# A change to a kernel

A Trainium2 kernel in raw Bass. Each change is traced through the code before it is run; then its result is given, and at the end why.

## The inputs

From the reference program:

~~~python
D_MODEL = 1024
BATCH = 1
SEQ = 1024
DEPTH = 1
BRANCH_WIDTH = D_MODEL // 2
N_BRANCHES = 4
CHUNK = 64
CONV_WIDTH = 4
NORM_EPS = 1e-6
HGRN_HEADS = 4
HGRN_EXPAND = BRANCH_WIDTH // HGRN_HEADS
HGRN_FDIM = HGRN_HEADS * HGRN_EXPAND
HGRN_VDIM = BRANCH_WIDTH
HGRN_VHEAD = HGRN_VDIM // HGRN_HEADS
SSD_DINNER = BRANCH_WIDTH
SSD_HEADDIM = 64
SSD_HEADS = SSD_DINNER // SSD_HEADDIM
SSD_GROUPS = 2
SSD_HPG = SSD_HEADS // SSD_GROUPS
SSD_STATE = 64
SSD_CONV_DIM = SSD_DINNER + 2 * SSD_GROUPS * SSD_STATE
GLA_HEADS = 4
GLA_KDIM = BRANCH_WIDTH // 2
GLA_VDIM = BRANCH_WIDTH
GLA_HEAD_K = GLA_KDIM // GLA_HEADS
GLA_HEAD_V = GLA_VDIM // GLA_HEADS
GLA_GATE_RANK = 16
GLA_GATE_NORMALIZER = 16.0
LRU_WIDTH = BRANCH_WIDTH
LRU_BLOCKS = 8
LRU_BLOCK = LRU_WIDTH // LRU_BLOCKS
LRU_C = 8.0
D_FF = ((8 * D_MODEL // 3 + 255) // 256) * 256
D_IN = sum(IN_SPLITS)
F32 = jnp.float32
_first_inputs = first_inputs
_narrow_inputs = first_inputs
DEPTH_2 = 2
D_HEAD = 64
GRID_W = 64
def setup_inputs(seed=0):
    out = dict(first_inputs(seed))
    for name, value in second_inputs(seed + 1).items():
        if name != "x":
            out[name + "_2"] = value
    return out
def setup_inputs(seed=0):
    import zlib
    import numpy as np
    out = dict(_drawn_inputs(seed))
    spreads = {}
    factors = {'gla_gate_b': 3.336,
     'lru_ba': 8.0,
     'lru_bx': 5.877,
     'norm_e_2': 3.571,
     'gq_a_2': 8.0,
     'gk_a_2': 8.0,
     'rpb_a_2': 4.7,
     'gq_b_2': 8.0,
     'gk_b_2': 8.0,
     'g_cq_2': 8.0,
     'g_ckv_2': 7.996,
     'gq_c_2': 8.0,
     'gk_c_2': 8.0,
     'gq_d_2': 21.64,
     'lam_q1_2': 16.159,
     'lam_k1_2': 34.712,
     'lam_k2_2': 42.564,
     'gk_d_2': 8.0,
     'g_sub_d_2': 8.0}
    for name, (base, spread) in spreads.items():
        noise = np.random.default_rng([zlib.crc32(name.encode()), seed]).standard_normal(out[name].shape)
        drawn = base * np.exp(spread * noise) if base else spread * noise
        out[name] = __import__('jax').numpy.asarray(drawn.astype(out[name].dtype))
    for name, factor in factors.items():
        out[name] = (out[name] * factor).astype(out[name].dtype)
    return out
~~~

## The kernel

This version passes the check below. Parts that the changes do not touch are left out, as marked.

~~~python
from contextlib import ExitStack
import itertools
import math
import numpy as np
import concourse.bass as bass
from concourse import mybir
F32 = mybir.dt.float32
F32R = mybir.dt.float32r
I32 = mybir.dt.int32
ALU = mybir.AluOpType
ACT = mybir.ActivationFunctionType
AX = mybir.AxisListType
P = 128
D = 1024
L = 1024
KD = D // P
NT = L // P
EPS = 1e-6
HQ, HF, HI, HG = 0, 512, 1024, 1536
SZ, SX, SDT = 2048, 2560, 3328
GQ, GK, GV, GG, GLR = 3336, 3592, 3848, 4360, 4872
LX, LG, MG = 4888, 5400, 5912
# ... lines 23 to 48 left out
def build(nc, a):
    with ExitStack() as ctx:
# ... lines 51 to 57 left out
        XH = sb("XH", [P, KD, L], F32R)
        ACC = nc.alloc_sbuf_tensor_at("ACC", [P, KD, L], F32, offset=xh_at)
        XL = nc.alloc_sbuf_tensor_at("XL", [P, KD, L], F32R, offset=h_at)
# ... lines 61 to 64 left out
        WR = sb("WR", [P, 4, 8, P])
        WH = sb("WH", [P, 4, 8, P], F32R)
        WL = nc.alloc_sbuf_tensor_at("WL", [P, 4, 8, P], F32R, offset=w_at)
# ... lines 68 to 71 left out
        PS = [ctx.enter_context(nc.psum_tensor(f"ps{i}", [P, L], F32)) for i in range(4)]
# ... lines 73 to 75 left out
        s_dve_step = sem("dve_step")
# ... lines 77 to 85 left out
        s_wsplit = sem("wsplit")
# ... lines 87 to 102 left out
        s_ys = sem("ys")
# ... lines 104 to 120 left out
        gate_out = [sem("gate_out_even"), sem("gate_out_odd")]
# ... lines 122 to 152 left out
        filled = [ctx.enter_context(nc.semaphore(f"filled{i}")) for i in range(4)]
        freed = [ctx.enter_context(nc.semaphore(f"freed{i}")) for i in range(4)]
        w_in = [ctx.enter_context(nc.semaphore(f"w_in{i}")) for i in range(4)]
        def A(i):
            return AR[:, i, :]
# ... lines 158 to 177 left out
        splits = []
        nw = [0]
        nsplit = [0]
        def bank(name):
            return J[name] % 4
        def turn(name):
            return J[name] // 4 + 1
        GU = {}
# ... lines 186 to 188 left out
        KREADY = []
        GROUPS = [(0, 8), (8, 8), (16, 6)]
        RS = [A(23)[:, 544 + 16 * j:560 + 16 * j] for j in range(4)]
        CQ, CK = [8, 9, 4, 5], [10, 11, 6, 7]
# ... lines 193 to 200 stand in the diff
        def weave(main, side):
            main, side = iter(main), iter(side)
            for _ in main:
                next(side, None)
# ... lines 205 to 215 left out
        win, wbr, wout, wfi, wfo = a["w_in"][0], a["w_branch"][0], a["w_out"][0], a["w_ffn_in"][0], a["w_ffn_out"][0]
        wie, woe, wio, woo = a["w_in_e_2"][0], a["w_out_e_2"][0], a["w_in_o_2"][0], a["w_out_o_2"][0]
        wcq, wckv = a["w_cq_b_2"][0], a["w_ckv_b_2"][0]
        def cols(w, c0, m=P, k0=0, nk=8):
            return w[k0 * P:(k0 + nk) * P, c0:c0 + m].rearrange("(k p) c -> p k c", p=P)
        @block.tensor
        def _(pe):
            def opn(name):
                n = njobs[0]
                njobs[0] += 1
                assert name not in J, name
                J[name] = n
                return PS[n % 4], n
            def weight(src, n, m=P, kp=P, nk=8, dup=False):
                w = nw[0]
                nw[0] += 1
                loads.append((src, n, m, kp, nk, dup))
                return w
            def gemm(name, src, rhs, m=P, kp=P, nk=8, dup=False):
                pt, n = opn(name)
                pe.wait_ge(freed[n % 4], n // 4)
                w = weight(src, n, m, kp, nk, dup)
# ... lines 238 to 243 left out
            def two_after_norm(jobs, norm):
# ... lines 245 to 253 left out
                pe.wait_ge(s_wsplit, nsplit[0])
# ... lines 255 to 263 left out
                for k in range(KD):
                    pe.wait_ge(s_xlo[k % 2], t * (KD // 2) + k // 2 + 1)
                    for pt, n, slot in places:
                        for h in range(2):
                            mm = pe.matmul(pt[:, h * 512:h * 512 + 512], WH[:, slot, k, :],
                                           XL[:, k, h * 512:h * 512 + 512], start=False, stop=k == KD - 1,
# ... lines 270 to 272 left out
            def three(pt, slot, m):
                for h in range(2):
                    passes = [(k, WH, XH) for k in range(KD)] + [(k, WL, XH) for k in range(KD)] \
                        + [(k, WH, XL) for k in range(KD)]
                    for i, (k, wp, xp) in enumerate(passes):
                        mm = pe.matmul(pt[0:m, h * 512:h * 512 + 512], wp[:, slot, k, 0:m],
                                       xp[:, k, h * 512:h * 512 + 512], start=i == 0, stop=i == 3 * KD - 1)
                return mm
            def split_gemm(name, src, nk, hi, lo, ready=None):
                pt, n = opn(name)
                pe.wait_ge(freed[n % 4], n // 4)
                w = weight(src, n, P, P, nk)
                splits.append(("weight", w, P, nk))
                nsplit[0] += 1
                pe.wait_ge(s_wsplit, nsplit[0])
                passes = [(k, WH, hi) for k in range(nk)] + [(k, WL, hi) for k in range(nk)] \
                    + [(k, WH, lo) for k in range(nk)]
                for h in range(2):
                    for i, (k, wp, xp) in enumerate(passes):
                        if ready is not None and h == 0:
                            ready(i, k)
                        mm = pe.matmul(pt[:, h * 512:h * 512 + 512], wp[:, w % 4, k, :],
                                       xp(k)[:, h * 512:h * 512 + 512], start=i == 0, stop=i == 3 * nk - 1)
                mm.then_inc(filled[n % 4], 1)
            gates_done = [0]
            def mg():
                g = gates_done[0]
                gates_done[0] += 1
                xgemm(("mg", g), cols(win, MG + g * P))
            def xgemm(name, src, m=P, dup=False):
                pt, n = opn(name)
                pe.wait_ge(freed[n % 4], n // 4)
                w = weight(src, n, m, P, 8, dup)
                splits.append(("weight", w, m, 8))
# ... lines 307 to 312 stand in the diff
                for t in range(NT):
                    mm = pe.transpose(pt[:, t * P:t * P + P], src[:, t * P:t * P + P], IDENT)
                mm.then_inc(filled[n % 4], 1)
            def sums(name, kind, srcs, m=P):
                pt, n = opn(name)
                pe.wait_ge(freed[n % 4], n // 4)
                kinds = (kind,) * len(srcs) if isinstance(kind, str) else kind
                for i in range(4):
                    for j, s in enumerate(srcs):
# ... lines 322 to 329 left out
            def spread(name, roots, heads=1):
                spreads[0] += 1
                pe.wait_ge(s_newton, spreads[0])
                pt, n = opn(name)
# ... lines 334 to 386 left out
            banks = []
# ... lines 388 to 419 left out
            def gla_q(u):
                xgemm(("q", u), cols(win, HQ + u * P if u < 4 else GQ + (u - 4) * P))
            def gla_k(u):
                xgemm(("k", u), cols(win, HF + u * P if u < 4 else GK + (u - 4) * P))
# ... lines 424 to 459 left out
            gla_k(0)
            for u in range(6):
                nh = 1 if u < 4 else 2
                if u == 4:
                    xgemm(("glr",), cols(win, GLR, 16), m=16)
                    spread(("onb", 3, 0), A(22))
                if u < 4:
                    vc, gc = [HI + u * P], [HG + u * P]
                else:
# ... lines 469 to 471 left out
                    vc = [GV + (2 * w + hh) * P for hh in range(2)]
                    gc = [GG + (2 * w + hh) * P for hh in range(2)]
                dk = P // nh
                pe.wait_ge(freed[bank(("q", u))], turn(("q", u)))
                pe.wait_ge(freed[bank(("k", u))], turn(("k", u)))
                for l in range(-1, NLEV):
                    if l == 0 and u < 4:
                        mg()
                    if l >= 0:
# ... lines 481 to 504 stand in the diff
                        elif kind == "v":
                            xgemm(("v", u, hh), cols(win, vc[hh]))
                        else:
                            pe.wait_ge(freed[bank(("v", u, hh))], turn(("v", u, hh)))
                            transposes(("vt", u, hh), A(24))
# ... lines 510 to 516 stand in the diff
                    xgemm(("lx", 0), cols(win, LX))
                pe.wait_ge(freed[bank(("kdt", u))], turn(("kdt", u)))
                vtok = [A(25), A(13)]
                for hh in range(nh):
                    pe.wait_ge(freed[bank(("vt", u, hh))], turn(("vt", u, hh)))
                pt, n = opn(("U", u))
                pe.wait_ge(freed[n % 4], n // 4)
                for t in range(NT - 1):
                    for hh in range(nh):
                        c = slice(t * P, t * P + P)
# ... lines 527 to 534 stand in the diff
                    am = [A(23), A(12)][hh]
                    r = slice(hh * dk, hh * dk + dk)
                    if hh == 1:
                        spread(("onb", u, 0), A(22))
                    pt, n = opn(("o", u, hh))
                    pe.wait_ge(freed[n % 4], n // 4)
                    for t in range(NT):
                        c = slice(t * P, t * P + P)
                        mm = pe.matmul(pt[:, c], vtok[hh][:, c], am[:, c], start=True, stop=t == 0)
# ... lines 544 to 558 stand in the diff
            for f in range(4):
                if f < 3:
                    xgemm(("lx", f + 1), cols(win, LX + (f + 1) * P))
                if f == 0:
                    spread(("onb", 5, 1), A(22))
                    mg()
                pe.wait_ge(s_conv, 6 + f + 1)
                pe.wait_ge(s_bd_in, 64)
                for i, nm in enumerate(("lr", "li")):
                    pt, n = opn((nm, f))
# ... lines 569 to 573 left out
                if f < 3:
                    xgemm(("lg", f + 1), cols(win, LG + (f + 1) * P))
            def run(iters, jobs, first=None, ready={}):
# ... lines 577 to 581 left out
                for k, (ws, _) in enumerate(jobs):
                    for src, nk in ws:
                        body.append((src, n0 + k, nk))
                loads.append(("run", iters, nj, body))
                ns0 = nsplit[0]
                per = sum(rhs is None for _, rhs in jobs)
                if per:
                    splits.extend(("weight", w0 + i * nwt + at, P, 8) for i in range(iters)
                                  for at, (_, rhs) in enumerate(jobs) if rhs is None)
                nsplit[0] += per * iters
                njobs[0] += nj * iters
                nw[0] += nwt * iters
                with pe.Fori(0, iters) as i:
                    w, ns = w0, ns0
                    for k, (ws, rhs) in enumerate(jobs):
# ... lines 597 to 599 left out
                        if rhs is None:
                            ns += 1
                            pe.wait_ge(s_wsplit, i * per + ns)
# ... lines 603 to 608 left out
                        for src, nk in ws:
                            if k in ready:
                                pe.wait_ge(s_ys, ready[k])
# ... lines 612 to 738 left out
            def prep_c(h):
                p = h // 2
                if h % 2:
                    pe.wait_ge(freed[bank(("vc", p))], turn(("vc", p)))
# ... lines 743 to 754 left out
                if h % 2 == 0:
                    src = wckv.rearrange("k (h c) -> k h c", c=128)[:, 2 * p:2 * p + 2, 64:128]
# ... lines 757 to 775 left out
            def attend_windows(ready):
                nu = 32
                base = cnt["unit"]
                for s in range(nu + LAG + 1):
# ... lines 780 to 802 left out
                    if LAG + 1 <= s < nu + LAG + 1:
# ... lines 804 to 809 left out
                        for rr in range(2):
                            r = 2 * u + rr
                            r0 = min(max(r - 4, 0), 8)
                            vt = (A(12 + p % 2) if r0 % 2 == 0 else A(18 + p % 2))
# ... lines 814 to 983 left out
        def _(sp):
# ... lines 985 to 990 left out
            def load(w, src, m, kp, nk, dup):
                dst = WR[:, w % 4]
                if len(src.shape) == 2:
                    dst = dst[0:kp, 0, 0:m]
                elif src.shape[1] == 2 and src.shape[2] == 64:
                    dst = dst[:, 0, :].rearrange("p (h c) -> p h c", h=2)
                elif dup:
                    dst = dst.rearrange("p k (two c) -> p k two c", two=2)[:, 0:nk, 0, :]
                    sp.dma_start(dst, src).then_inc(s_half_in, 16)
                    dst = WR[:, w % 4].rearrange("p k (two c) -> p k two c", two=2)[:, 0:nk, 1, :]
                    sp.wait_ge(s_half_in, 16 * (dups[0] + 1))
                    dups[0] += 1
                else:
                    dst = dst[:, 0:nk, 0:m]
                sp.dma_start(dst, src).then_inc(w_in[w % 4], 16)
            dups = [0]
            w = 0
            for e in loads:
                if e[0] == "run":
                    _, iters, nj, body = e
                    nb = len(body)
                    def issue(i, kk, prev):
                        src, _, nk = body[kk]
                        wm, c0, ii, step, k0 = src(i)
# ... lines 1015 to 1034 left out
                elif e[0] == "gate":
                    g = e[1]
                    if g == 0:
                        sp.wait_ge(s_ys, 16)
                    sp.wait_ge(gate_out[g % 2], 16 * (g // 2 + 1))
# ... lines 1040 to 1043 left out
                else:
                    src, n, m, kp, nk, dup = e
# ... lines 1046 to 1052 left out
        def _(act):
            done = {}
            def tick(sem):
                done[sem.name] = done.get(sem.name, 0) + 1
                return done[sem.name]
# ... lines 1058 to 1063 left out
            def other(function):
                table[0] = ""
                return function
            def seeds(name, x, eps=epsc):
                logs()
                act.wait_ge(filled[bank(name)], turn(name))
                act.activation(x[:, 0:P], PS[bank(name)][:, 0:P], ACT.Ln, bias=eps).then_inc(s_act_step, 1)
                act.wait_ge(s_act_step, tick(s_act_step))
                act.activation(x[:, 0:P], x[:, 0:P], ACT.Exp, scale=-0.5).then_inc(s_seed, 1)
                act.wait_ge(s_seed, tick(s_seed))
# ... lines 1074 to 1087 left out
            def rms(i):
                seeds(("norm", i), A(25), eps2c if i == 3 else epsc)
                for k in range(KD):
                    act.wait_ge(s_normed, norm_turn(i) * KD + k + 1)
                    act.activation(XH[:, k, :], A(8 + k), ACT.Copy).then_inc(s_xhi, 1)
# ... lines 1093 to 1114 left out
            def ssd_silu(k):
                act.wait_ge(s_conv, k + 1)
                act.activation(A(8 + k), A(8 + k), other(ACT.Silu)).then_inc(s_ssd_silu, 1)
# ... lines 1118 to 1139 left out
            act.activation(A(1)[0:8, :], A(1)[0:8, :], other(ACT.Ln), bias=1.0).then_inc(s_dt_ln, 1)
# ... lines 1141 to 1160 left out
            def gate_store(slot):
                g = gates_at[0]
                gates_at[0] += 1
                act.wait_ge(filled[bank(("mg", g))], turn(("mg", g)))
                if g >= 1:
                    act.wait_ge(gate_out[(g - 1) % 2], 16 * ((g - 1) // 2 + 1))
                act.activation(A(slot), PS[bank(("mg", g))][:, :], other(ACT.Sigmoid)).then_inc(freed[bank(("mg", g))], 1)
                act.wait_ge(freed[bank(("mg", g))], turn(("mg", g)))
                act.dma_start(a["gates"][g], A(slot)).then_inc(gate_out[g % 2], 16)
            def gate_landed():
                g = gates_at[0] - 1
                act.wait_ge(gate_out[g % 2], 16 * (g // 2 + 1))
# ... lines 1173 to 1181 left out
            for fz in range(4):
# ... lines 1183 to 1185 left out
                if fz == 2:
                    act.wait_ge(s_ys, 2)
# ... lines 1188 to 1200 left out
            def lru_x(k):
# ... lines 1202 to 1204 left out
                act.activation(A(LX_RAW[k % 2]), PS[bank(("lx", k))][:, :], ACT.Copy)\
                    .then_inc(freed[bank(("lx", k))], 1)
                act.wait_ge(freed[bank(("lx", k))], turn(("lx", k)))
            def lru_gate(k):
                if k >= 2:
                    act.wait_ge(s_ys, 12 + k - 1)
                act.wait_ge(filled[bank(("lg", k))], turn(("lg", k)))
                act.activation(A(LX_GATE[k % 2]), PS[bank(("lg", k))][:, :], other(ACT.Gelu_apprx_tanh))\
                    .then_inc(freed[bank(("lg", k))], 1)
                act.wait_ge(freed[bank(("lg", k))], turn(("lg", k)))
            def block_diagonal():
                act.wait_ge(s_bd_zero, 1)
                bd = A(20).rearrange("p (i f c) -> p i f c", i=2, c=P)
                for i, w in enumerate((a["lru_wa"][0], a["lru_wx"][0])):
# ... lines 1219 to 1221 left out
            def gla_q(u):
                act.wait_ge(filled[bank(("q", u))], turn(("q", u)))
                act.activation(A(16), PS[bank(("q", u))][:, :], other(ACT.Silu) if u < 4 else ACT.Copy,
                               scale=1.0 if u < 4 else 0.125).then_inc(freed[bank(("q", u))], 1)
                act.wait_ge(freed[bank(("q", u))], turn(("q", u)))
            def gla_k(u):
                act.wait_ge(filled[bank(("k", u))], turn(("k", u)))
                t = PS[bank(("k", u))]
                if u < 4:
                    act.activation(A(17), t[:, :], other(ACT.Sigmoid), scale=-1.0).then_inc(s_act_step, 1)
                    act.wait_ge(s_act_step, tick(s_act_step))
                    act.activation(A(18), t[:, :], ACT.Copy)\
                        .then_inc(freed[bank(("k", u))], 1)
                else:
# ... lines 1236 to 1241 stand in the diff
            for u in range(6):
                nh = 1 if u < 4 else 2
                if u == 4:
                    act.wait_ge(filled[bank(("glr",))], turn(("glr",)))
                    act.activation(A(11)[0:16, :], PS[bank(("glr",))][0:16, :], ACT.Copy)\
# ... lines 1247 to 1258 left out
                act.activation(A(19), A(19), other(ACT.Ln), bias=1.0).then_inc(s_lnr, 1)
                act.wait_ge(s_lnr, tick(s_lnr))
                if 1 <= u < 4:
                    gate_store(9)
                for l in range(NLEV):
                    act.wait_ge(s_expo, u * NLEV + l + 1)
                    act.activation(A(XLEV[l % 3]), A(XLEV[l % 3]), ACT.Exp).then_inc(s_expd, 1)
# ... lines 1266 to 1293 stand in the diff
                    act.wait_ge(filled[bank(("o", u, hh))], turn(("o", u, hh)))
                    t = PS[bank(("o", u, hh))]
                    act.activation(A(24), t[:, :], ACT.Copy).then_inc(s_act_step, 1)
# ... lines 1297 to 1300 left out
                    if u < 4 or u == 4 and hh:
                        gla_q(u + 1)
                    elif hh:
# ... lines 1304 to 1312 stand in the diff
                    lru_x(k + 1)
                if k == 0:
                    gate_store(27)
                act.wait_ge(s_ys, 12 + k)
                act.wait_ge(filled[bank(("lr", k))], turn(("lr", k)))
                act.activation(A(18), PS[bank(("lr", k))][:, :], other(ACT.Sigmoid), bias=par("ba", k))\
# ... lines 1319 to 1321 left out
                act.activation(A(19), PS[bank(("li", k))][:, :], other(ACT.Sigmoid), bias=par("bx", k))\
# ... lines 1323 to 1325 left out
                act.activation(A(21), A(18), other(ACT.Tanh), scale=SM[:, 8 + k:9 + k]).then_inc(s_lru_q, 1)
# ... lines 1327 to 1330 left out
                act.activation(A(21), A(21), other(ACT.Sqrt), scale=2.0).then_inc(s_lru_q, 1)
# ... lines 1332 to 1334 left out
            while gates_at[0] < 32:
                gate_store(27 + gates_at[0] % 2)
            reload()
            for b in range(4):
                for k in range(4):
                    act.wait_ge(s_ys, 16)
# ... lines 1341 to 1343 left out
                    act.activation(R(16 + 4 * (b % 2) + k), A(4 * b + k), ACT.Copy).then_inc(s_yhi, 1)
                    act.wait_ge(s_yhi, tick(s_yhi))
            for i in range(KD):
                act.wait_ge(s_acc, 2 * KD + i + 1)
                act.activation(R(i), ACC[:, i, :], ACT.Copy).then_inc(s_mhi, 1)
# ... lines 1349 to 1352 left out
            def hidden_high(t, k):
                nu = J[("ffn_in", t // 8)] + 2 * k + 1
                act.wait_ge(freed[nu % 4], nu // 4 + 1)
                act.activation(R(k), A(26 + t % 2), ACT.Copy).then_inc(s_hidhi, 1)
                act.wait_ge(s_hidhi, tick(s_hidhi))
            for g, (t0, nt) in enumerate(GROUPS):
                for k in range(nt):
# ... lines 1360 to 1363 left out
                    act.activation(A(24 + k % 2), PS[ng % 4][:, :], other(ACT.Silu)).then_inc(freed[ng % 4], 1)
# ... lines 1365 to 1373 left out
            act.activation(A(24), PS[bank(("norm_fb",))][:, :], ACT.Copy).then_inc(freed[bank(("norm_fb",))], 1)
# ... lines 1375 to 1378 left out
            def rotated(dst, src, starts, half, landed=s_rot_in[0]):
                for r in starts:
                    act.dma_start(dst[r:r + half, :], src[r + half:r + 2 * half, :]).then_inc(landed, 16)
                    act.dma_start(dst[r + half:r + 2 * half, :], src[r:r + half, :]).then_inc(landed, 16)
            def raw(name, dst, sq, m=P, gain=1.0, turned=None):
                act.wait_ge(filled[bank(name)], turn(name))
                t = PS[bank(name)]
                act.activation(dst[0:m, :], t[0:m, :], ACT.Copy, scale=gain).then_inc(s_act_step, 1)
                act.wait_ge(s_act_step, tick(s_act_step))
                if turned is not None:
                    tmp, starts, half, landed = turned
# ... lines 1390 to 1411 left out
            def to_sbuf(name):
                act.wait_ge(filled[bank(name)], turn(name))
                act.activation(A(27), PS[bank(name)][:, :], ACT.Copy).then_inc(freed[bank(name)], 1)
                act.wait_ge(freed[bank(name)], turn(name))
            def to_tokens(name, dst):
                act.wait_ge(filled[bank(name)], turn(name))
                act.activation(dst, PS[bank(name)][:, :], ACT.Copy).then_inc(freed[bank(name)], 1)
# ... lines 1419 to 1450 left out
            def gate(name, dst):
                act.wait_ge(filled[bank(name)], turn(name))
                act.activation(dst, PS[bank(name)][:, :], other(ACT.Silu)).then_inc(freed[bank(name)], 1)
                act.wait_ge(freed[bank(name)], turn(name))
                logs()
            def prep_bkv():
# ... lines 1457 to 1463 left out
                for dst, src in ((A(11)[0:64], A(10)[64:128]), (A(11)[64:128], A(10)[64:128]),
                                 (A(10)[64:128], A(10)[0:64])):
                    act.activation(dst, src, ACT.Copy).then_inc(s_kdup, 1)
# ... lines 1467 to 1477 left out
            def prep_c0():
                tables(1)
                for j in range(2):
                    act.wait_ge(filled[bank(("cq", j))], turn(("cq", j)))
                    t = PS[bank(("cq", j))]
                    act.activation(A(18 + j), t[:, :], ACT.Copy).then_inc(s_act_step, 1)
# ... lines 1484 to 1497 left out
                act.activation(A(21)[64:96, :], A(21)[64:96, :], ACT.Copy, scale=PAR[64:96, c:c + 1]).then_inc(s_act_step, 1)
# ... lines 1499 to 1502 left out
                act.activation(A(9)[96:128, :], A(21)[64:96, :], ACT.Copy).then_inc(s_act_step, 1)
                act.wait_ge(s_act_step, tick(s_act_step))
                yield
            def prep_c(h):
# ... lines 1507 to 1521 left out
                act.activation(kt[0:64, :], t[0:64, :], ACT.Copy, scale=par("gkc", 0, 64)).then_inc(s_act_step, 1)
# ... lines 1523 to 1526 left out
                act.activation(kt[64:96, :], A(9)[96:128, :], ACT.Copy).then_inc(s_act_step, 1)
# ... lines 1528 to 1642 left out
            def high(k, last):
                act.wait_ge(freed[bank(last)], turn(last))
                act.activation(XH[:, k, :], A(k), ACT.Copy).then_inc(s_ehi, 1)
# ... lines 1646 to 1683 left out
            act.wait_ge(s_out_in, 16 * NT)
        @block.vector
        def _(v):
            done = {}
            def tick(sem):
                done[sem.name] = done.get(sem.name, 0) + 1
                return done[sem.name]
# ... lines 1691 to 1723 left out
            def norm(i, w):
# ... lines 1725 to 1732 left out
                for k in range(1, KD, 2):
                    v.wait_ge(s_xhi, t * KD + k + 1)
                    TT(XL[:, k, :], A(8 + k), XH[:, k, :], ALU.subtract).then_inc(s_xlo[1], 1)
# ... lines 1736 to 1751 left out
            def conv(src, dst, w, nf, fi, b):
                TS(dst, src, par(w, 3 * nf + fi), par(b, fi), ALU.mult, ALU.add).then_inc(s_dve_step, 1)
                v.wait_ge(s_dve_step, tick(s_dve_step))
                for s in (1, 2, 3):
                    STT(dst[:, s:L], src[:, 0:L - s], par(w, (3 - s) * nf + fi), dst[:, s:L], ALU.mult, ALU.add).then_inc((s_conv if s == 3 else s_dve_step), 1)
# ... lines 1757 to 1792 left out
            for k in range(4):
                v.wait_ge(filled[bank(("xt", k))], turn(("xt", k)))
                t = PS[bank(("xt", k))]
                for hh in range(2):
                    h = 2 * k + hh
                    o = xdt[:, :, h * 64:h * 64 + 64]
                    step = TT(o, tt(t[:, :])[:, :, hh * 64:hh * 64 + 64],
                          th(0)[:, :, h, :].to_broadcast([P, NT, 64]), ALU.mult)
                    if hh:
                        step.then_inc(freed[bank(("xt", k))], 1)
                        v.wait_ge(freed[bank(("xt", k))], turn(("xt", k)))
                    else:
                        step.then_inc(s_dve_step, 1)
                        v.wait_ge(s_dve_step, tick(s_dve_step))
                for hh in range(2):
                    h = 2 * k + hh
                    TT(xdd[:, :, h * 64:h * 64 + 64], xdt[:, :, h * 64:h * 64 + 64],
                          th(256)[:, :, h, :].to_broadcast([P, NT, 64]), ALU.mult).then_inc((s_xdt if hh else s_dve_step), 1)
# ... lines 1811 to 1849 left out
            for k in range(4):
# ... lines 1851 to 1859 left out
                if k % 2:
# ... lines 1861 to 1865 left out
                    for j in (k - 1, k):
                        STT(A(4 + j), A(8 + j), par("snw", j), rb[:, :], ALU.mult, ALU.mult).then_inc(s_ys, 1)
                        v.wait_ge(s_ys, tick(s_ys))
# ... lines 1869 to 1898 left out
            for u in range(6):
                nh = 1 if u < 4 else 2
# ... lines 1901 to 1906 left out
                if nh == 2:
                    TS(A(18), A(18), 1.0 / 16.0).then_inc(s_dve_step, 1)
                    v.wait_ge(s_dve_step, tick(s_dve_step))
                for t in range(NT):
# ... lines 1911 to 1917 left out
                def expo(l):
                    s = 64 >> l
                    nb = L // (2 * s)
                    x, b = halves(A(XLEV[l % 3]), l), halves(A(20), l)
                    mid = b[:, :, 0, s - 1:s].to_broadcast([P, nb, s])
                    TT(x[:, :, 0, :], mid, b[:, :, 0, :], ALU.subtract).then_inc(s_dve_step, 1)
                    v.wait_ge(s_dve_step, tick(s_dve_step))
                    TT(x[:, :, 1, :], b[:, :, 1, :], mid, ALU.subtract).then_inc(s_expo, 1)
                    v.wait_ge(s_expo, tick(s_expo))
                def pred(l):
# ... lines 1928 to 1935 stand in the diff
                            s = 64 >> l
                            nb = P // (2 * s)
                            step = v.copy_predicated(
# ... lines 1939 to 1947 stand in the diff
                    if l >= 1:
                        pred(l - 2)
                    if l < NLEV - 1:
# ... lines 1951 to 1959 left out
                TT(tt(A(15)), b[:, :, P - 1:P].to_broadcast([P, NT, P]), b, ALU.subtract).then_inc(s_qdec, 1)
# ... lines 1961 to 1975 left out
                for c in range(1, NT - 1):
                    el = A(18)[:, c * P + P - 1:c * P + P]
                    STT(s[:, (c + 1) * P:(c + 2) * P], s[:, c * P:c * P + P], el, t[:, c * P:c * P + P],
                           ALU.mult, ALU.add).then_inc((s_g_state if c == NT - 2 else s_dve_step), 1)
                    v.wait_ge((s_g_state if c == NT - 2 else s_dve_step), tick((s_g_state if c == NT - 2 else s_dve_step)))
# ... lines 1981 to 1983 left out
                for hh in range(nh):
                    newton(("on", u, hh), A(22))
                    ob = ("onb", u, hh)
                    STT(A(24), A(24), par("hnw" if u < 4 else "gnw"), spread(ob)[:, :], ALU.mult, ALU.mult)\
                        .then_inc(freed[bank(ob)], 1)
# ... lines 1989 to 1995 stand in the diff
                v.wait_ge(freed[bank(("lx", k))], turn(("lx", k)))
                conv(A(LX_RAW[k % 2]), A(LXC[k % 2]), "lcw", 4, k, "lcb")
            lru_conv(0)
            for k in range(4):
# ... lines 2000 to 2015 left out
                TT(A(12 + k), A(22), A(LX_GATE[k % 2]), ALU.mult).then_inc(s_ys, 1)
                v.wait_ge(s_ys, tick(s_ys))
# ... lines 2018 to 2022 left out
            def lower_merged(i):
                v.wait_ge(s_mhi, i + 1)
                TT(XH[:, i, :], ACC[:, i, :], R(i), ALU.subtract).then_inc(s_mlo, 1)
# ... lines 2026 to 2028 left out
            v.wait_ge(gate_out[1], 16 * 16)
# ... lines 2030 to 2188 left out
            def attend(kind, nu, scale, odst, gate, nv, o0):
                base = cnt["unit"]
                nm = 2 if kind == "D" else 1
                for s in range(nu + LAG + 1 + (4 if kind == "D" else 0)):
                    if s < nu:
# ... lines 2194 to 2196 left out
                        for m in range(nm):
                            v.wait_ge(filled[bank(("S", b, m))], turn(("S", b, m)))
                            t = PS[bank(("S", b, m))]
                            if kind == "A":
# ... lines 2201 to 2203 left out
                                for rr in range(2):
                                    r = 2 * (b % 8) + rr
                                    off = min(max(r - 4, 0), 8) - r + 7
                                    step = STT(A(16 + b % 2)[:, rr * 512:rr * 512 + 512], t[:, rr * 512:rr * 512 + 512],
                                           0.125, A((4 if rr else 25) + p % 2)[:, off * 64:off * 64 + 512], ALU.mult, ALU.add)
                                    if rr:
                                        step.then_inc(freed[bank(("S", b, 0))], 1)
                                        v.wait_ge(freed[bank(("S", b, 0))], turn(("S", b, 0)))
                                    else:
                                        step.then_inc(s_dve_step, 1)
# ... lines 2214 to 2332 left out
            def low(k):
                v.wait_ge(s_ehi, tick_of["ehi"] + 1)
                tick_of["ehi"] += 1
                TT(R(k), A(k), XH[:, k, :], ALU.subtract).then_inc(s_elo, 1)
# ... lines 2337 to 2365 left out
        def _(pool):
            done = {}
            def tick(sem):
                done[sem.name] = done.get(sem.name, 0) + 1
                return done[sem.name]
            for e in splits:
                if e[0] == "weight":
# ... lines 2373 to 2377 left out
                    pool.tensor_tensor(lo, full, hi, ALU.subtract).then_inc(s_wsplit, 1)
                    pool.wait_ge(s_wsplit, tick(s_wsplit))
# ... lines 2380 to 2428 left out
        for d0, half, ang in starts:
# ... lines 2430 to 2509 left out
~~~

## The check

Each version is built for the chip and then run in the instruction-level simulator with its race detector on. The run must end, and the outputs must be finite and agree with the reference within bounds. A version can fail by a data race, a semaphore race, a deadlock, NaN or inf, wrong values, a read of memory that it has not written, or a refusal by the build. The simulator fills memory that was never written with NaN and refuses most reads of bytes that still belong to an earlier tile.

## Change 1, to the kernel above

~~~diff
--- before.py
+++ after.py
@@ -193,8 +193,9 @@
         PROB = {"B": [A(i) for i in (16, 17, 18, 19)], "C": [A(16), A(17), A(24), MSKF]}
         XLEV = [21, 22, 28]
         LX_RAW, LXC, LX_GATE = [17, 24], [23, 25], [16, 26]
-        FILL = {1: {0: [("g", 0)], 2: [("v", 0)], 4: [("vt", 0)]},
-                2: {-1: [("g", 0)], 0: [("g", 1)], 1: [("v", 0)], 2: [("vt", 0), ("v", 1)], 4: [("vt", 1)]}}
+        FILL = {1: {4: [("vt", 0)]}, 2: {}}
+        LATE = {1: {3: [("g", 0)], 4: [("v", 0)], 6: [("vt", 0)]},
+                2: {1: [("g", 0)], 3: [("g", 1)], 4: [("v", 0)], 5: [("vt", 0)], 6: [("v", 1)]}}
         def norm_turn(i):
             return i - (i > 2)
         block = ctx.enter_context(nc.Block())
@@ -307,6 +308,26 @@
                 nsplit[0] += 1
                 pe.wait_ge(s_wsplit, nsplit[0])
                 three(pt, w % 4, m).then_inc(filled[n % 4], 1)
+            def xhalves(name, src):
+                pt, n = opn(name)
+                pe.wait_ge(freed[n % 4], n // 4)
+                w = weight(src, n)
+                splits.append(("weight", w, P, 8))
+                nsplit[0] += 1
+                pe.wait_ge(s_wsplit, nsplit[0])
+                for h in range(2):
+                    passes = [(k, WH, XH) for k in range(KD)] + [(k, WL, XH) for k in range(KD)] \
+                        + [(k, WH, XL) for k in range(KD)]
+                    for i, (k, wp, xp) in enumerate(passes):
+                        mm = pe.matmul(pt[:, h * 512:h * 512 + 512], wp[:, w % 4, k, :],
+                                       xp[:, k, h * 512:h * 512 + 512], start=i == 0, stop=i == 3 * KD - 1)
+                    if h:
+                        mm.then_inc(filled[n % 4], 1)
+                    yield
+            def mg_halves():
+                g = gates_done[0]
+                gates_done[0] += 1
+                return xhalves(("mg", g), cols(win, MG + g * P))
             def transposes(name, src, p=P, m=P):
                 pt, n = opn(name)
                 pe.wait_ge(freed[n % 4], n // 4)
@@ -481,24 +502,52 @@
                         pe.wait_ge(s_xlev, u * NLEV + l + 1)
                     x1, x2 = (A(17), A(16)) if l < 0 else (A(XLEV[l % 3]),) * 2
                     banks = []
-                    for hh in range(nh):
+                    for hh in range(nh if l < 0 else 1):
                         pt, n = opn(("P", u, l, hh))
                         pe.wait_ge(freed[n % 4], n // 4)
                         banks.append((pt, n))
                     for t in range(NT):
                         c = slice(t * P, t * P + P)
-                        for hh, (pt, n) in enumerate(banks):
+                        for hh in range(nh):
                             r = slice(hh * dk, hh * dk + dk)
                             if l < 0:
+                                pt, n = banks[hh]
                                 mm = pe.matmul(pt[:, c], x1[r, c], x2[r, c], start=True, stop=True)
                             else:
                                 later = x2[r, c].rearrange("p (b h s) -> p b h s", h=2, s=64 >> l)[:, :, 1, :]
-                                out = pt[:, t * 64:t * 64 + 64].rearrange("p (b s) -> p b s", s=64 >> l)
+                                o = hh * 512 + t * 64
+                                out = pt[:, o:o + 64].rearrange("p (b s) -> p b s", s=64 >> l)
                                 mm = pe.matmul(out, x1[r, c], later, start=True, stop=True)
-                            if t == NT - 1:
+                            if t == NT - 1 and (l < 0 or hh == nh - 1):
                                 mm.then_inc(filled[n % 4], 1)
                     if u == 5 and l < 0:
                         spread(("onb", 4, 1), A(22))
+                    if u >= 4:
+                        if l < 0:
+                            xgemm(("g", u, 0), cols(win, gc[0]))
+                            mg()
+                        elif l == 0:
+                            half = xhalves(("g", u, 1), cols(win, gc[1]))
+                        elif l == 2:
+                            half = xhalves(("v", u, 0), cols(win, vc[0]))
+                        elif l == 4:
+                            pe.wait_ge(freed[bank(("v", u, 0))], turn(("v", u, 0)))
+                            transposes(("vt", u, 0), A(24))
+                            half = xhalves(("v", u, 1), cols(win, vc[1]))
+                        elif l == 6:
+                            GU[u] = gates_done[0]
+                            half = mg_halves()
+                        if l >= 0:
+                            next(half)
+                        if l == 6:
+                            pe.wait_ge(freed[bank(("v", u, 1))], turn(("v", u, 1)))
+                            transposes(("vt", u, 1), A(24))
+                    if u < 4 and l >= 0:
+                        if l in (0, 2, 5):
+                            half = xhalves(("g", u, 0), cols(win, gc[0])) if l == 0 else \
+                                xhalves(("v", u, 0), cols(win, vc[0])) if l == 2 else mg_halves()
+                        if l != 4:
+                            next(half)
                     for kind, hh in FILL[nh].get(l, ()):
                         if kind == "g":
                             xgemm(("g", u, hh), cols(win, gc[hh]))
@@ -510,7 +559,8 @@
                 pe.wait_ge(s_kdec, u + 1)
                 transposes(("kdt", u), A(15))
                 if u < 4:
-                    gla_q(u + 1)
+                    half = xhalves(("q", u + 1), cols(win, HQ + (u + 1) * P if u < 3 else GQ))
+                    next(half)
                 elif u == 4:
                     gla_k(u + 1)
                 else:
@@ -527,8 +577,7 @@
                         mm = pe.matmul(pt[hh * dk:hh * dk + dk, c], A(27)[:, t * P + hh * dk:t * P + hh * dk + dk],
                                        vtok[hh][:, c], start=True, stop=True)
                 mm.then_inc(filled[n % 4], 1)
-                if u < 4:
-                    gla_k(u + 1)
+                next(half)
                 pe.wait_ge(s_a_done, u + 1)
                 pe.wait_ge(s_g_state, u + 1)
                 for hh in range(nh):
@@ -544,15 +593,19 @@
                         if t:
                             mm = pe.matmul(pt[:, c], A(19)[r, c], A(16)[r, c], start=False, stop=True)
                     mm.then_inc(filled[n % 4], 1)
-                    if u == 4 and hh:
+                    if u < 4:
+                        gla_k(u + 1)
+                    elif hh == 0:
+                        half = mg_halves()
+                        next(half)
+                    elif u == 4:
                         gla_q(u + 1)
-                    elif hh:
+                    else:
                         xgemm(("lg", 0), cols(win, LG))
-                    if hh == nh - 1:
-                        GU[u] = gates_done[0]
-                        mg()
                     pe.wait_ge(freed[bank(("o", u, hh))], turn(("o", u, hh)))
                     sums(("on", u, hh), "w128", [A(21)])
+                    if u >= 4 and hh == 0:
+                        next(half)
                 if u < 3:
                     mg()
                     spread(("onb", u, 0), A(22))
@@ -1236,6 +1289,14 @@
                     act.activation(A(17), t[:, :], ACT.Copy)\
                         .then_inc(freed[bank(("k", u))], 1)
                 act.wait_ge(freed[bank(("k", u))], turn(("k", u)))
+            def leave(kind, u, hh):
+                name = (kind, u, hh)
+                act.wait_ge(s_ys, 4 + u if u < 4 else 8 + 2 * (u - 4))
+                act.wait_ge(filled[bank(name)], turn(name))
+                dst = {"g": [A(26), A(14)], "v": [A(24), A(24)], "vt": [A(25), A(13)]}[kind][hh]
+                act.activation(dst, PS[bank(name)][:, :], other(ACT.Silu) if kind == "g" else ACT.Copy)\
+                    .then_inc(freed[bank(name)], 1)
+                act.wait_ge(freed[bank(name)], turn(name))
             act.wait_ge(s_ys, 4)
             gla_q(0)
             gla_k(0)
@@ -1266,28 +1327,30 @@
                     act.wait_ge(s_expd, tick(s_expd))
                     if l == 1 and u < 4:
                         gate_store(10)
-                    for kind, hh in FILL[nh].get(l - 2, ()):
-                        name = (kind, u, hh)
-                        act.wait_ge(s_ys, 4 + u if u < 4 else 8 + 2 * (u - 4))
-                        act.wait_ge(filled[bank(name)], turn(name))
-                        dst = {"g": [A(26), A(14)], "v": [A(24), A(24)], "vt": [A(25), A(13)]}[kind][hh]
-                        act.activation(dst, PS[bank(name)][:, :], other(ACT.Silu) if kind == "g" else ACT.Copy)\
-                            .then_inc(freed[bank(name)], 1)
-                        act.wait_ge(freed[bank(name)], turn(name))
+                    for kind, hh in LATE[nh].get(l, ()):
+                        leave(kind, u, hh)
+                    if l == 1 and u >= 4:
+                        gate_store(10)
                 act.wait_ge(s_qdec, u + 1)
                 act.activation(A(15), A(15), ACT.Exp).then_inc(s_dec_exp, 1)
                 act.wait_ge(s_dec_exp, tick(s_dec_exp))
                 act.activation(A(18), A(20), ACT.Exp).then_inc(s_dec_exp, 1)
                 act.wait_ge(s_dec_exp, tick(s_dec_exp))
+                if u >= 4:
+                    leave("vt", u, 1)
                 act.wait_ge(filled[bank(("kdt", u))], turn(("kdt", u)))
                 act.activation(A(27), PS[bank(("kdt", u))][:, :], ACT.Copy)\
                     .then_inc(freed[bank(("kdt", u))], 1)
                 act.wait_ge(freed[bank(("kdt", u))], turn(("kdt", u)))
-                if u == 4:
+                if u < 4:
+                    gate_store(10)
+                elif u == 4:
                     gla_k(u + 1)
                 elif u == 5:
                     lru_x(0)
                     block_diagonal()
+                if u >= 4:
+                    gate_store(10)
                 for hh in range(nh):
                     if hh:
                         act.wait_ge(s_ys, 8 + 2 * (u - 4) + 1)
@@ -1304,9 +1367,9 @@
                         lru_gate(0)
                     if u < 4:
                         gla_k(u + 1)
-                    if hh == nh - 1:
+                    seeds(("on", u, hh), A(22))
+                    if u >= 4 and hh == 0:
                         gate_store(10 if u < 5 else 27)
-                    seeds(("on", u, hh), A(22))
             act.wait_ge(s_ys, 12)
             for k in range(4):
                 if k < 3:
@@ -1928,8 +1991,9 @@
                     m = MSK[:, l % (NLEV + 1):l % (NLEV + 1) + 1, :]
                     for hh in range(nh):
                         am = [A(23), A(12)][hh]
-                        v.wait_ge(filled[bank(("P", u, l, hh))], turn(("P", u, l, hh)))
-                        x = PS[bank(("P", u, l, hh))]
+                        name = ("P", u, l, hh if l < 0 else 0)
+                        v.wait_ge(filled[bank(name)], turn(name))
+                        x = PS[bank(name)]
                         if l < 0:
                             step = v.copy_predicated(tt(am), m.to_broadcast([P, NT, P]), tt(x[:, :]))
                         else:
@@ -1939,9 +2003,13 @@
                                 am.rearrange("p (t b h s) -> p t b h s", b=nb, h=2, s=s)[:, :, :, 1, :],
                                 m.rearrange("p o (b h s) -> p o b h s", h=2, s=s)[:, :, :, 1, :]
                                 .to_broadcast([P, NT, nb, s]),
-                                x[:, 0:512].rearrange("p (t b s) -> p t b s", b=nb, s=s))
-                        step.then_inc(freed[bank(("P", u, l, hh))], 1)
-                        v.wait_ge(freed[bank(("P", u, l, hh))], turn(("P", u, l, hh)))
+                                x[:, hh * 512:hh * 512 + 512].rearrange("p (t b s) -> p t b s", b=nb, s=s))
+                        if l < 0 or hh == nh - 1:
+                            step.then_inc(freed[bank(name)], 1)
+                            v.wait_ge(freed[bank(name)], turn(name))
+                        else:
+                            step.then_inc(s_dve_step, 1)
+                            v.wait_ge(s_dve_step, tick(s_dve_step))
                 expo(0)
                 v.wait_ge(freed[bank(("q", u))], turn(("q", u)))
                 for l in range(NLEV):
@@ -1989,7 +2057,7 @@
                     v.wait_ge(freed[bank(ob)], turn(ob))
                     dst = A(u) if u < 4 else A(8 + 2 * (u - 4) + hh)
                     if u == 5 and hh == 0:
-                        v.wait_ge(gate_out[GU[4] % 2], 16 * (GU[4] // 2 + 1))
+                        v.wait_ge(gate_out[GU[5] % 2], 16 * (GU[5] // 2 + 1))
                     TT(dst, A(24), [A(26), A(14)][hh], ALU.mult).then_inc(s_ys, 1)
                     v.wait_ge(s_ys, tick(s_ys))
             def lru_conv(k):
~~~

### Trace

1. Hunks in order.
- Tables: `FILL` shrinks and `LATE` is new. `LATE` sets when ACT evacuates g, v and vt (vt1 apart).
- PE generators: `xhalves` and `mg_halves` open a job, do 24 matmuls on half 0 and yield, then do half 1, increment `filled` and yield.
- PE level loop: for l >= 0 one P job holds both heads (hh at column hh*512 of PS). New fill jobs run at each level.
- PE after kdt: q(u+1) becomes halves for u < 4. A bare `next(half)` replaces gla_k after the U matmuls.
- PE output loop: gla_k moves here, and a third mg is added for u >= 4.
- ACT: `leave` is factored out, `gate_store(10)` is called in new places, and vt1 leaves after the decay exps.
- DVE: pred reads the shared P job, and the A(10) guard becomes `GU[5]`.

2. Do the gates pair up by count? PE per u < 4: `mg()` at l == 0 and `mg_halves()` at l == 5, plus the tail `mg()` for u < 3. That is 4+4+3 = 11. PE per u >= 4: l < 0, l == 6 and hh == 0, giving 6. The total is 17. ACT: `gate_store(9)` 3, l == 1 store 4+2, post-kdt store 4+2, hh == 0 store 2. This is also 17, and the order in each unit matches. Later gates take the next index on both sides.

3. Does the eager/lazy mix misname anything? `mg_halves` takes its gate number at the call. `xhalves` runs `opn` only at the first `next`, which follows immediately in every place. At u = 4, l = 6, `GU[u] = gates_done[0]` therefore names the job opened there.

4. Does a unit with u < 4 move? Numbering jobs from the unit's first: P(-1)=0, mg=1, P0=2, g=3, P1=4, P2=5, v=6, P3=7, P4=8, vt=9, P5=10, mg'=11, P6=12, kdt=13, q'=14, U=15. The rule is `pe.wait_ge(freed[n % 4], n // 4)`, so job n needs job n-4 freed.
- P2 needs mg: ACT stores it at l == 1.
- P3 needs g: g finishes its second half at l = 1 and leaves at ACT l = 3, needing only expo(3).
- P4 needs P1, freed by pred(1). P5 needs v, full at l = 3 and gone at ACT l = 4.
- P6 needs P4, freed by pred(4) at DVE l = 6. kdt needs vt, gone at ACT l = 6.
- U=15 needs mg'=11. Its second half was issued at l = 6, before U, so `filled` is reachable, and ACT's `gate_store(10)` follows kdt's evacuation.
- q'=14 is split around U=15 only, a distance of one.
These units progress.

5. Is the merged P legal? At l = 3, t = 7, hh = 1 the output starts at column 512+448 and ends at 1024. One PS tile is 4 KiB per partition, two PSUM banks, so head 0 is in one bank and head 1 in the other. The two row groups (rows 0-63, 64-127) do not share a bank, which keeps to the Trainium skill's PSUM page: different row tiles must not write one bank and quadrant at the same time. DVE increments `freed` only at `hh == nh - 1`, after both reads, and the first read's `s_dve_step` has its own wait. PE increments `filled` on the last matmul only; matmuls complete in program order.

6. Unit u = 4, jobs numbered from its first P: P(-1,0)=0, P(-1,1)=1, g0=2, mg=3, P0=4, g1=5 (halves at l = 0, 1), P1=6, P2=7, v0=8 (l = 2, 3), P3=9, P4=10, vt0=11, v1=12 (l = 4, 5), P5=13, P6=14, mg=15 (first half at l = 6), vt1=16, kdt=17, k(5)=18, U=19.
- P1 needs g0: `LATE[2][1]`. P2 needs mg 3: the `l == 1 and u >= 4` store. P3 needs g1: `LATE[2][3]`.
- v1=12 needs v0=8: `LATE[2][4]`. mg=15 needs vt0=11: `LATE[2][5]`. vt1=16 needs v1=12: `LATE[2][6]`, with v1's second half issued at l = 5.
- kdt=17 needs P5, k(5)=18 needs P6; DVE supplies both.
So PE arrives at U.

7. What does U=19 need? It lands on the bank pair of 19 % 4 = 3, shared with job 15 (15 % 4 = 3). A constant offset changes both numbers equally, so the clash holds for any true job number. Let m be the true number of the mg job. The code `pt, n = opn(("U", u))` and `pe.wait_ge(freed[n % 4], n // 4)` waits for m // 4 + 1, that is, for mg itself to be freed.

8. Can mg be freed before that wait? Its `filled` increment sits under `if h: mm.then_inc(filled[n % 4], 1)`, the second half. Unit 4 issues the first half at `if l >= 0: next(half)` with l = 6. The next `next(half)` is after the U matmuls, at the line that replaced `gla_k(u + 1)`. Between them PE issues vt1, kdt and k(5), and no other `next`. The printed lines from l = 6 through `opn(("U", u))` are continuous, so no hidden job or `next` fits there.

9. Who else could increment that freed count? `gate_store` frees mg, and first does `act.wait_ge(filled[bank(("mg", g))], turn(("mg", g)))`. After vt1, kdt and `gla_k(5)`, ACT reaches `gate_store(10)` and blocks there. DVE may finish pred(6), but it cannot pass the state chain without U. PE waits for ACT's free, and ACT waits for PE's second half: a closed cycle. The earlier code issued whole jobs only, so it never held a half-open job across four openings. Unit 5 has the same shape with lx(0) in place of k(5).

10. Remaining places. The output-loop gate for u >= 4, hh = 0: mg opens, then `sums` opens the next job, then `next(half)` closes it. The distance is one, safe by itself. A(10): u = 5, hh = 0 writes A(10), and the DVE waits on `gate_out` of `GU[5]`, the last gate staged in A(10) before it; the following store uses 27. The load-side waits on WR and the splits' waits are left out and are not judged.

11. Weighing. The counts, the merged P job and the A(10) guard hold. The half-open mg job in unit 4 spans vt1, kdt and k(5), and U reuses its bank before the second half is issued. This depends on program order and counts alone, so it is certain on every schedule. No earlier fault was found in units 0 to 3. The forecast is a deadlock, with PE at U of unit 4 and ACT at the gate store.

Verdict before the run: it deadlocks (chance of passing: 3 in 100).

### Result

The version deadlocked.

~~~text
DeadlockException: Deadlock detected!
simulate(): machine quiescent with 50 timeline(s) still parked — deadlock:
  core 0 I-18533: parked on SemWait { wait: SyncWait { sync_type: semaphore, id: 192, ant_name: Some("filled2"), wait_mode: sem_ge_imm, wait_value: Some(39), wait_reg: None }, receive_overhead_ns: 0 }
  core 0 I-19792: parked on SemWait { wait: SyncWait { sync_type: semaphore, id: 192, ant_name: Some("filled2"), wait_mode: sem_ge_imm, wait_value: Some(39), wait_reg: None }, receive_overhead_ns: 4 }
  core 0 I-24179: parked on SemWait { wait: SyncWait { sync_type: semaphore, id: 192, ant_name: Some("filled2"), wait_mode: sem_ge_imm, wait_value: Some(40), wait_reg: None }, receive_overhead_ns: 7 }
  core 0 I-29273: parked on SemWait { wait: SyncWait { sync_type: semaphore, id: 200, ant_name: Some("w_in2"), wait_mode: sem_ge_imm, wait_value: Some(224), wait_reg: None }, receive_overhead_ns: 35 }
[cut]
~~~

## Trying a fix

Steps 7 to 9 found this. The parked waits on `filled2` at 39 and 40 are likely the waits for unit 4's half-open mg job and its successor U on one bank. The message is cut and names no engine; `w_in2` at 224 is likely a later load. Unit 5 is mended too.

~~~diff
--- before.py
+++ after.py
@@ -559,4 +559,6 @@
                 pe.wait_ge(s_kdec, u + 1)
                 transposes(("kdt", u), A(15))
+                if u >= 4:
+                    next(half)
                 if u < 4:
                     half = xhalves(("q", u + 1), cols(win, HQ + (u + 1) * P if u < 3 else GQ))
@@ -578,5 +580,6 @@
                                        vtok[hh][:, c], start=True, stop=True)
                 mm.then_inc(filled[n % 4], 1)
-                next(half)
+                if u < 4:
+                    next(half)
                 pe.wait_ge(s_a_done, u + 1)
                 pe.wait_ge(s_g_state, u + 1)
@@ -1343,13 +1346,10 @@
                     .then_inc(freed[bank(("kdt", u))], 1)
                 act.wait_ge(freed[bank(("kdt", u))], turn(("kdt", u)))
-                if u < 4:
-                    gate_store(10)
-                elif u == 4:
+                gate_store(10)
+                if u == 4:
                     gla_k(u + 1)
                 elif u == 5:
                     lru_x(0)
                     block_diagonal()
-                if u >= 4:
-                    gate_store(10)
                 for hh in range(nh):
                     if hh:
~~~

The second mg half now runs after kdt and before k(5) or lx(0), so `filled` rises before U waits for the bank. ACT stores the gate directly after kdt, so the store no longer stands behind `block_diagonal`, whose `s_bd_zero` may depend on U. Job numbers and gate counts stay. The risk is a fault in left-out waits of units 4 and 5 or the LRU part that the deadlock hid. Chance of passing: 80 in 100.

The patched version passed the check.

The pass shows that closing mg before k(5) or lx(0), together with the earlier store on ACT, ends the deadlock; the patched version was not run on a chip. It cures the fault but gives up the half that was to run between the U matmuls and the output matmuls in units 4 and 5. Moving `gate_store(10)` ahead of `gla_k` and `block_diagonal` guessed at left-out lines and was not tested alone.

## Why change 1 failed

The rule comes from the code's rotation over four PSUM tiles: `pe.wait_ge(freed[n % 4], n // 4)` makes job n wait until job n-4 is freed, and a job can be freed only after its `filled` increment. Before the change each `mg()` raised `filled` before the next job opened. The semaphore waits are real, and the Trainium skill's "Debugging Trainium Hangs" page lists unsatisfiable waits as a cause of hangs, so a chip would hang too (not run).

The trace in hindsight. Steps 6 to 9 decided it, and they hold. Recounted, both sides of step 2 give 17 gates, and the numbers of steps 4 and 6 hold. The pass of the patched version supports steps 5 and 10 on the merged P job and the `GU[5]` guard, in the simulator only. Step 10 left the weight-load waits open because their lines are left out; the pass shows that they do not block in the patched version.

To carry over. When a job that signals only at its second half is split around other work on a ring of N slots (four PSUM tiles here), count the jobs that the same engine opens between the halves: if the N-th opening comes before the second half in that engine's program order, its slot wait can never be met.
